# A change to a kernel

A Trainium2 kernel in raw Bass. Each change is traced through the code before it is run; then its result is given, and at the end why.

## The inputs

From the reference program:

~~~python
D_MODEL = 1024
BATCH = 1
SEQ = 128
DEPTH = 4
DEC_BATCH = 1
DEC_SEQ = 256
PAST_LEN = 128
GRID_W = 64
N_MIXERS = 3
N_GMLP_LAYERS = (DEPTH + 2) // 3
N_SSD_LAYERS = (DEPTH + 1) // 3
N_HGRN_LAYERS = DEPTH // 3
ALPHA = (2.0 * DEPTH) ** 0.25
BETA = (8.0 * DEPTH) ** -0.25
LN_EPS = 1e-5
GMLP_CHUNK = 128
GMLP_WIDTH = 2 * D_MODEL
GMLP_GROUPS = 8
GMLP_GROUP_DIM = GMLP_WIDTH // GMLP_GROUPS
SSD_INNER = 2 * D_MODEL
SSD_HEADDIM = 64
SSD_HEADS = SSD_INNER // SSD_HEADDIM
SSD_GROUPS = 4
SSD_STATE = 128
SSD_CONV = 3
SSD_CHUNK = 128
SSD_CONV_DIM = SSD_INNER + 2 * SSD_GROUPS * SSD_STATE
SSD_IN_DIM = SSD_INNER + SSD_CONV_DIM + 2 * SSD_HEADS
HGRN_HEADS = 8
HGRN_KDIM = 128
HGRN_VDIM = D_MODEL // HGRN_HEADS
HGRN_KW = HGRN_HEADS * HGRN_KDIM
HGRN_VW = HGRN_HEADS * HGRN_VDIM
HGRN_CHUNK = 64
HGRN_IN_DIM = 3 * HGRN_KW + 2 * HGRN_VW
N_EXPERTS = 16
N_EXPERT_GROUPS = 4
EXPERTS_PER_GROUP = N_EXPERTS // N_EXPERT_GROUPS
TOP_K = 2
D_EXPERT = 256
~~~

The reference program's inputs, by name, type and shape:

~~~text
x_prompt: float32 [1, 128, 1024]
x_sample: float32 [1, 256, 1024]
state_ssd: float32 [1, 1, 2, 32, 64, 128]
state_hgrn: float32 [1, 1, 2, 8, 128, 128]
c: float32 [1, 1024]
c_ctx: float32 [1024]
w_mod: float32 [4, 1024, 6144]
b_mod: float32 [4, 6144]
ln_g: float32 [4, 2, 1024]
ln_b: float32 [4, 2, 1024]
gmlp_w_in: float32 [2, 1024, 4096]
gmlp_ln_g: float32 [2, 2048]
gmlp_ln_b: float32 [2, 2048]
gmlp_w_s: float32 [2, 8, 128, 128]
gmlp_b_s: float32 [2, 8, 128]
gmlp_w_out: float32 [2, 2048, 1024]
ssd_w_in: float32 [1, 1024, 5184]
ssd_conv_w: float32 [1, 3, 3072]
ssd_conv_b: float32 [1, 3072]
ssd_dt_bias: float32 [1, 2, 32]
ssd_a_log: float32 [1, 2, 32]
ssd_d_skip: float32 [1, 32]
ssd_norm_g: float32 [1, 2048]
ssd_w_out: float32 [1, 2048, 1024]
hgrn_w_in: float32 [1, 1024, 5120]
hgrn_lb_logits: float32 [4, 2, 1024]
hgrn_norm_g: float32 [1, 128]
hgrn_w_out: float32 [1, 1024, 1024]
moe_w_router: float32 [1024, 16]
moe_b_router: float32 [16]
moe_w_gu: float32 [4, 16, 1024, 512]
moe_w_down: float32 [4, 16, 256, 1024]
~~~

## The kernel

This version passes the check below. Parts that the changes do not touch are left out, as marked.

~~~python
import math
from contextlib import ExitStack
import concourse.bass as bass
import numpy as np
from concourse import mybir
F32 = mybir.dt.float32
F32R = mybir.dt.float32r
U32 = mybir.dt.uint32
I32 = mybir.dt.int32
BF16 = mybir.dt.bfloat16
ALU = mybir.AluOpType
ACT = mybir.ActivationFunctionType
AX = mybir.AxisListType
P = 128
D = 1024
KD = D // P
# ... lines 17 to 23 left out
GW = 2 * D
# ... lines 25 to 32 left out
SUB = 1024
RAW = 4
RING = 8
SPL = 4
# ... lines 37 to 43 stand in the diff
COLS = [("bmod", DEPTH * 48), ("lng", DEPTH * 16), ("lnb", DEPTH * 16), ("glng", 32), ("glnb", 32),
        ("convw", 72), ("convb", 24), ("dskip", 16), ("sng", 16), ("lbl", 64), ("hng", 1), ("cond", 16),
        ("dtb", 64), ("alog", 64), ("brout", 16), ("gkey", NG), ("ekey", NE)]
COL, _at = {}, 0
# ... lines 48 to 51 left out
def moe_mods(l):
    n = MODC - 2 * MOD_GROUP
    return {j * STEPS // n: j for j in range(n)} if l + 1 < DEPTH else {}
def moe_order(l):
    mods, order = moe_mods(l), []
    for s in range(STEPS):
        order += [("A", s), ("B", s)] + ([("M", mods[s])] if s in mods else []) + ([("D", s - 1)] if s else [])
    return order + [("D", STEPS - 1)]
def stream_plan():
    places, rows, wide = {}, [], []
    def part(name, n, k=KD, w=False):
        for _ in range(n):
# ... lines 64 to 70 stand in the diff
        if kind == "gmlp":
            for c in range(8):
                part(("mod", 0), 0 if l else V_MODS[c], 0)
                part((l, "v"), 1)
            part((l, "u"), 8)
        elif kind == "ssd":
            part((l, "dt"), 1); part((l, "xs"), 12); part((l, "z"), 8)
        else:
            part((l, "q"), 4)
            for c in range(8):
                part(("mod", l), 1 if c < MOD_GROUP else 0, 0)
                part((l, "f"), 1)
            part((l, "i"), 4); part((l, "g"), 4)
            outs, k = 4, KD
        for c in range(outs):
            for owner, _ in out_mods(l, c, outs):
                part(("mod", owner), 1, 0)
            part((l, "out"), 1, k)
        for what, _ in moe_order(l):
            part(("mod", l + 1) if what == "M" else (l, what), 1, 0 if what == "M" else -1, True)
    return places, rows, ring_slots(wide)
def ring_slots(wide):
    slots, fills, before, held, count, narrow, i = [], [], [], {}, [0] * RING, 0, 0
# ... lines 94 to 106 left out
def out_mods(l, c, outs):
    todo = ([(l, MODC - MOD_GROUP + j) for j in range(MOD_GROUP)] if l % 3 < 2 else []) + \
           ([(l + 1, j) for j in range(MOD_GROUP)] if l + 1 < DEPTH else [])
# ... lines 110 to 117 left out
def trunk(nc, A, O):
    places, chunk_rows, (slot_of, fill_of, held_before) = stream_plan()
    NCHUNK = len(chunk_rows)
    NSUB = 2 * NCHUNK
    order_of = [s for s in range(NSUB) if chunk_rows[s // 2] > 0]
    nth = [0]
# ... lines 124 to 130 stand in the diff
        def sem(name):
            return ctx.enter_context(nc.semaphore(name))
        place = [0]
        limit = 53200 * 4
# ... lines 135 to 144 left out
        ring = at("ring", [P, RING, 2 * SUB], F32, place[0])
# ... lines 146 to 155 left out
        ident = fixed("ident", [P, P])
# ... lines 157 to 159 left out
        cond = fixed("cond_s", [P, KD, 2])
# ... lines 161 to 163 left out
        def ar(name, shape, dt=F32, kb=0.0):
            return at(name, shape, dt, AR + int(kb * KB))
# ... lines 166 to 174 left out
        AR = place[0]
        sq = ar("ln_sq", [P, KD, T], F32, 0)
        h32 = ar("h32", [P, KD, T], F32, 12)
# ... lines 178 to 183 stand in the diff
        gws = ar("gws", [P, 8, P], F32, 72)
        gu = ar("gu", [P, 4, T], F32, 76)
        gat = ar("gat", [P, T], F32, 82)
# ... lines 187 to 194 left out
        thi = at("thi", [P, NT, D], F32R, hoff)
        tlo = at("tlo", [P, NT, D], F32R, hoff + 4 * KD * T)
        iota = ar("iota", [P, NW * P], F32, 36)
        ohi = ar("ohi", [P, NW, D], F32R, 0)
        olo = ar("olo", [P, NW, D], F32R, 24)
# ... lines 200 to 248 left out
        hv = ar("hv", [P, NT, D], F32, 60)
# ... lines 250 to 264 left out
        hon = ar("hon", [P, 2, T], F32, 80)
        hsq = ar("hsq", [P, 2, T], F32, 84)
        ps = ctx.enter_context(nc.psum_tensor("ps", [P, 8, 512], F32))
        def bank(b):
# ... lines 269 to 275 stand in the diff
            group_ready rank_done slot_ready spread_ready gid_ready cw_ready cws_done cws_ready dslot_ready srow_done srow_ready
            gather_done xg_ready moe_used sg_ready hid_ready hidt_done hidt_ready ohi_ready olo_ready back_ready moe_done
            dve_step act_step pool_step out_done ssd_in gstat_done gstd_done dt_act dt_vec acs_done
            stage_ready conv_ready xbc_ready xpose_done xpose_read cb_done cb_read s0_in
# ... lines 280 to 284 left out
        S = {n: sem(n) for n in names}
# ... lines 286 to 289 left out
        def _(sp):
            def load(c, src):
                p = held_before[c]
                if p is None:
                    if slot_of[c] >= RAW:
# ... lines 295 to 300 stand in the diff
                    sp.wait_ge(S["moe_used"], used[p])
                fill(c, src)
            def fill(c, src):
                dst = ring[:, slot_of[c], :].rearrange("p (k n) -> p k n", k=src.shape[1])
                sp.dma_start(dst, src).then_inc(raw_in[slot_of[c]], 16)
            def run(name, start, end, view, lo=0):
                for j in range(start, end):
                    load(places[name][j], view[lo + j])
            def load_mod(l, q):
                load(places["mod", l][q], mview[l][q // MOD_GROUP][q % MOD_GROUP])
            def run_out(l, view):
                outs = len(places[l, "out"])
                for c in range(outs):
                    for owner, q in out_mods(l, c, outs):
                        load_mod(owner, q)
                    load(places[l, "out"][c], view[c])
            v8 = lambda w: w.rearrange("(k p) (c n) -> c p k n", p=P, n=2 * P)
            v16 = lambda w: w.rearrange("(k p) (c n) -> c p k n", p=P, n=P)
# ... lines 319 to 325 stand in the diff
                    sp.dma_start(ident[:, :], A["masks"][:, 0:P]).then_inc(S["x_in"], 16)
                    sp.dma_start(le0[:, :], A["masks"][:, P:2 * P]).then_inc(S["const_in"], 16)
                    sp.dma_start(wrt[:, :, :], A["w_router"].rearrange("(k p) e -> p k e", p=P)).then_inc(S["router_in"], 16)
            for l in range(DEPTH):
                kind = ("gmlp", "ssd", "hgrn")[l % 3]
                if kind == "gmlp":
                    g = l // 3
                    win = v8(A["gmlp_w_in"][g])
                    if l:
                        for c in range(EARLY):
                            load(places[l, "v"][c], win[8 + c])
                        sp.wait_ge(S["hl_ready"], 8 * (l + 1))
                    sp.dma_start(gws[:, :, :], A["gmlp_ws"][g]).then_inc(S["gmlp_in"], 16)
                    sp.dma_start(gbs[:, :, :], A["gmlp_bs"][g:g + 1, :].partition_broadcast(P)).then_inc(S["gmlp_in"], 16)
                    for c in range(EARLY if l else 0, 8):
                        for j in range(0 if l else V_MODS[c]):
                            load_mod(0, START_MODS + sum(V_MODS[:c]) + j)
                        load(places[l, "v"][c], win[8 + c])
                    run((l, "u"), 0, 8, win)
                    run_out(l, v16(A["gmlp_w_out"][g]))
                elif kind == "ssd":
# ... lines 347 to 350 left out
                    sp.wait_ge(S["hl_ready"], 8 * (l + 1))
                    sp.dma_start(tri[:, :, :], A["masks"][:, P:3 * P]).then_inc(S["ssd_in"], 16)
                    sp.dma_start(lim[:, :, :], A["masks"][:, 3 * P:5 * P]).then_inc(S["ssd_in"], 16)
# ... lines 354 to 356 left out
                    for g in range(SG_):
                        if g:
                            sp.wait_ge(S["y_read"], 6 * g)
                        else:
                            sp.wait_ge(S["acs_done"], 2)
                        sp.dma_start(s0[:, :, :], A["s_ssd"][:, :, g * 512:(g + 1) * 512].rearrange("d n c -> n d c")).then_inc(S["s0_in"], 16)
# ... lines 363 to 365 left out
                else:
                    w = v8(A["hgrn_w_in"][0])
                    run((l, "q"), 0, EARLY, w)
                    sp.wait_ge(S["hl_ready"], 8 * (l + 1))
                    sp.dma_start(lvl[:, :, :], A["levels"]).then_inc(S["hgrn_in"], 16)
                    sp.dma_start(hs0[:, :, :, :], A["s_hgrn"]).then_inc(S["hgrn_in"], 16)
                    run((l, "q"), EARLY, 4, w)
                    for c in range(8):
                        if c < MOD_GROUP:
                            load_mod(l, MODC - MOD_GROUP + c)
                        load(places[l, "f"][c], w[4 + c])
# ... lines 377 to 382 left out
                for what, j in moe_order(l):
                    if what == "M":
                        load_mod(l + 1, MOD_GROUP + j)
                        continue
                    w, e = divmod(j, EG)
                    if w >= NG and not first:
                        sp.wait_ge(S["gid_ready"], l + 1)
                        for i in range(NW - NG):
                            first[NG + i] = sp.value_load(gidx[0:1, i:i + 1], min_val=0, max_val=NE - EG)
                    one = slice(w * EG + e, w * EG + e + 1) if w < NG else bass.ds(first[w] + e, 1)
                    load(places[l, what][j], dn[one][0] if what == "D" else gu_[one][0][int(what == "B")])
            sp.wait_ge(S["x_ready"], 8 * (2 * DEPTH + 1))
            sp.dma_start(O["y_t"], x[:, :, :]).then_inc(S["out_done"], 16)
            sp.wait_ge(S["out_done"], 16)
            sp.wait_ge(S["st_out"], 16 * 2 * SG_)
            for d in range(2):
                sp.wait_ge(hst_out[d], 16 * HH)
        def sb(name, j=0):
            part = places[name]
            return 2 * part[j // 2] + j % 2 if j < 2 * len(part) else 2 * part[-1] + 2 + j - 2 * len(part)
# ... lines 403 to 412 left out
        def act_ssd(act, l, feed):
            for j in range(24):
# ... lines 415 to 428 left out
                act.wait_ge(S["sub_done"], nth[s] + 1)
# ... lines 430 to 432 left out
                act.activation(stg[:, j % 2, LC + 3:T + 3], ps[:, j % 4, LC:T], ACT.Copy).then_inc(S["stage_ready"], 1)
# ... lines 434 to 439 left out
            for n in range(15):
# ... lines 441 to 443 left out
                act.activation(dst, ps[:, 4 + n % 4, :], ACT.Copy).then_inc(S["xpose_read"], 1)
            for g in range(SG_):
                act.wait_ge(S["cb_done"], g + 1)
                act.activation(cb[:, :, :].rearrange("p t n -> p (t n)"), bank(6 + g % 2), ACT.Copy).then_inc(S["cb_read"], 1)
                for d in range(2):
                    act.wait_ge(S["st_done"], 4 * g + d + 1)
                    act.activation(sce[0][:, d, :, :].rearrange("p a b -> p (a b)"), ps[:, 4 + d, :], ACT.Copy).then_inc(S["stout_read"], 1)
# ... lines 451 to 453 left out
                for u in range(6 * g, 6 * g + 6):
# ... lines 455 to 468 left out
                    if z_pair(u) is not None:
                        act.wait_ge(S["sub_done"], nth[sb((l, "z"), z_pair(u) + 1)] + 1)
                        act.activation(ps[:, 4:6, 0:T], ps[:, 4:6, 0:T], ACT.Silu).then_inc(S["z_act"], 2)
            for j in range(17):
                if j % 2 == 0 and j < 8:
                    feed(sb((l, "z"), SCAN_Z + j // 2) + 3)
                if j % 2 == 0 and 2 <= j < 10:
                    f = SCAN_Z + j // 2 - 1
                    act.wait_ge(S["sub_done"], nth[sb((l, "z"), f)] + 1)
# ... lines 478 to 480 left out
                if j:
# ... lines 482 to 486 left out
                    act.activation(syh[:, j - 1, :], sgy[:, (j - 1) % 2, :], ACT.Copy).then_inc(S["syh_ready"], 1)
# ... lines 488 to 509 left out
        def pe_ssd(pe, l, claim, release, full, by_token, out_tiles):
            s = sb((l, "dt"))
            pe.wait_ge(S["lo_ready"], nth[s] + 2)
# ... lines 513 to 522 left out
            ins.then_inc(S["sub_done"], 2)
            for j in range(24):
                s = sb((l, "xs"), j)
                pe.wait_ge(S["lo_ready"], nth[s] + 1)
# ... lines 527 to 564 left out
            for g in range(SG_):
# ... lines 566 to 582 left out
                for u in range(6 * g, 6 * g + 6):
# ... lines 584 to 601 left out
                    if z_of(u) is not None:
                        f = z_of(u)
                        s = sb((l, "z"), f)
                        pe.wait_ge(S["lo_ready"], nth[s] + 1)
# ... lines 606 to 614 left out
            for j in range(16):
                if j % 2 == 0 and j < 8:
                    f = SCAN_Z + j // 2
                    s = sb((l, "z"), f)
                    pe.wait_ge(S["lo_ready"], nth[s] + 1)
# ... lines 620 to 626 left out
        def dve_ssd(dve, l, link, start_residual, residual, out_chunk_mods, mod_take):
            w3 = lambda n: dtw[:, n, :].rearrange("p (t h) -> p t h", t=NT)
            dve.wait_ge(S["sub_done"], nth[sb((l, "dt"))] + 2)
# ... lines 630 to 739 left out
            for m in range(KD):
                out_chunk_mods(l, m, 1)
                dve.wait_ge(S["sub_done"], nth[sb((l, "out"), 2 * m + 1)] + 1)
# ... lines 743 to 746 left out
        def act_hgrn(act, l, feed):
# ... lines 748 to 750 left out
            for j in range(8):
                s = sb((l, "q"), j)
                feed(s + 3)
                act.wait_ge(S["sub_done"], nth[s] + 1)
                act.activation(hq[:, j, :], bank(j % 4), ACT.Copy).then_inc(S["q_evac"], 1)
            for j in range(16):
                s = sb((l, "f"), j)
                feed(s + 3)
                act.wait_ge(S["sub_done"], nth[s] + 1)
                act.activation(hk[:, j // 8, j % 8, :], bank(j % 4), ACT.Sigmoid).then_inc(S["f_act"], 1)
            for c in range(4):
                s = sb((l, "i"), 2 * c)
                feed(s + 3)
                act.wait_ge(S["sub_done"], nth[s] + 2)
# ... lines 765 to 771 left out
            for h in range(HH):
# ... lines 773 to 780 left out
                if h:
                    act.wait_ge(S["o_done"], h)
                    act.activation(hq[:, h - 1, :], bank(2 + (h - 1) % 2), ACT.Copy).then_inc(S["o_read"], 1)
# ... lines 784 to 790 left out
                for j in range(2):
# ... lines 792 to 794 left out
                    act.activation(hsto[j][:, :], ps[:, 6 + j, 0:P], ACT.Copy).then_inc(S["stout_read"], 1)
                    act.wait_ge(S["stout_read"], 2 * SG_ + 2 * h + j + 1)
                    act.dma_start(O["n_hgrn"][:, j, h, :], hsto[j][:, :]).then_inc(hst_out[j], 16)
                for j in range(LEVELS):
                    n = LEVELS * h + j
                    act.wait_ge(S["u_sub"], n + 1)
                    act.wait_ge(S["w_sub"], n + 1)
                    act.activation(uw_at(h, j + 1)[:, :, :], uw_at(h, j + 1)[:, :, :], ACT.Exp).then_inc(S["u_exp"], 1)
            act.wait_ge(S["o_done"], HH)
            act.activation(hq[:, HH - 1, :], bank(2 + (HH - 1) % 2), ACT.Copy).then_inc(S["o_read"], 1)
# ... lines 805 to 821 left out
            for j in range(9):
                if j < 8:
                    s = sb((l, "g"), j)
                    feed(s + 3)
                    act.wait_ge(S["sub_done"], nth[s] + 1)
# ... lines 827 to 829 left out
                if j:
                    act.wait_ge(S["hon_ready"], j)
                    act.activation(hoh[:, j - 1, :], hon[:, (j - 1) % 2, :], ACT.Copy).then_inc(S["hoh_ready"], 1)
# ... lines 833 to 845 left out
        def pool_hgrn(pool, l, feed):
# ... lines 847 to 852 left out
            for h in range(HH):
# ... lines 854 to 856 left out
                for j in range(LEVELS + 1):
                    if j < LEVELS:
# ... lines 859 to 863 left out
                        pool.tensor_tensor(W[:, :, 0, :], G[:, :, 0, :], rg, ALU.subtract).then_inc(S["w_sub"], 1)
                    if j:
                        pool.wait_ge(S["u_exp"], LEVELS * h + j)
                        W = uw_at(h, j)[:, 1, :]
                        pool.tensor_tensor(W, W, hq[:, h, :], ALU.mult).then_inc(S["wq_ready"], 1)
# ... lines 869 to 872 left out
        def pe_hgrn(pe, l, claim, release, full, by_token, out_tiles, mod_sum):
            for part, n, name in (("q", 8, "q_evac"), ("f", 16, "f_act")):
                for j in range(n):
                    s = sb((l, part), j)
                    pe.wait_ge(S["lo_ready"], nth[s] + 1)
# ... lines 878 to 881 left out
            for c in range(4):
                s = sb((l, "i"), 2 * c)
                pe.wait_ge(S["lo_ready"], nth[s] + 2)
# ... lines 885 to 892 left out
            pe.wait_ge(S["mod_read"], 6 * l + 6)
            pe.wait_ge(S["hgrn_in"], 32)
            for h in range(HH):
# ... lines 896 to 904 left out
                for j in range(4):
# ... lines 906 to 909 left out
                    pe.transpose(ps[:, 4 + n % 2, 0:P], hkh[:, n % 2, :], ident[:, :]).then_inc(S["khT_done"], 1)
# ... lines 911 to 913 left out
                for j in range(LEVELS + 1):
                    n = (LEVELS + 1) * h + j
                    pe.wait_ge(S["uw_ready"], n + 1)
                    if j:
                        pe.wait_ge(S["wq_ready"], LEVELS * h + j)
# ... lines 919 to 940 left out
            def g_tile(j):
                s = sb((l, "g"), j)
                pe.wait_ge(S["lo_ready"], nth[s] + 1)
# ... lines 944 to 957 left out
        def dve_hgrn(dve, l, link, start_residual, residual, out_chunk_mods, mod_take, mod_chunk):
# ... lines 959 to 1062 left out
            for m in range(KD):
                out_chunk_mods(l, m, 2)
                dve.wait_ge(S["sub_done"], nth[sb((l, "out"), m)] + 1)
# ... lines 1066 to 1068 left out
        def split_waits(eng, n):
            c = order_of[n] // 2
            chunk_in(eng, c)
            if n >= SPL:
                eng.wait_ge(S["sub_done"], n - SPL + 1)
            for l in range(DEPTH - 1):
                if n == nth[end_of_experts(l)]:
                    eng.wait_ge(S["moe_used"], used[places[l, "D"][-1]])
                    eng.wait_ge(S["mac_step"], 4 * (mod_at.index(places["mod", l + 1][MODC - MOD_GROUP - 1]) + 1))
        def chunk_in(eng, c):
            eng.wait_ge(raw_in[slot_of[c]], 16 * fill_of[c])
# ... lines 1080 to 1093 left out
        def _(act):
            chain = Chain(act, S["act_step"])
            fed = [0]
            def high(n):
                s0 = order_of[n]
                split_waits(act, n)
                act.activation(split_sub(whi, s0), raw_sub(s0), ACT.Copy).then_inc(S["hi_ready"], 1)
            def feed(upto):
                first = min(upto - SPL + 1, NSUB)
                while fed[0] <= min(nth[first] + SPL - 1, nth[NSUB] - 1) and order_of[fed[0]] // 2 < first // 2 + RAW:
                    high(fed[0])
                    fed[0] += 1
            def layer_norm(q, last=False):
# ... lines 1107 to 1112 left out
                for k in range(KD):
# ... lines 1114 to 1116 left out
                    if w and not last:
                        act.wait_ge(S["h32_ready"], 8 * (q + 1) + k + 1)
                        act.activation(hh[:, k, :], h32[:, k, :], ACT.Copy).then_inc(S["hh_ready"], 1)
            def gmlp(l):
                u = l // 3
                for c in range(8):
                    s = sb((l, "v"), 2 * c)
                    feed(s + 3)
                    act.wait_ge(S["sub_done"], nth[s] + 2)
# ... lines 1126 to 1131 left out
                def product_high(j):
                    act.wait_ge(S["s32_ready"], 16 * u + j + 1)
                    act.activation(gsh[:, j, :], gs32[:, j % 2, :], ACT.Copy).then_inc(S["sh_ready"], 1)
                for j in range(16):
                    s = sb((l, "u"), j)
                    feed(s + 3)
                    act.wait_ge(S["sub_done"], nth[s] + 1)
# ... lines 1139 to 1148 left out
            def experts(l):
                n0 = STEPS * l
                def tokens_high(i):
                    act.wait_ge(S["tok_done"], 6 * l + i + 1)
                    act.activation(thi[:, i % NT, (i // NT) * 512:(i // NT) * 512 + 512], ps[:, i % 4, :], ACT.Copy).then_inc(S["thi_ready"], 1)
                def hidden_over(s):
                    act.wait_ge(S["hidt_done"], n0 + s + 1)
                    if s >= 2:
                        act.wait_ge(S["moe_used"], used[places[l, "D"][s - 2]])
                    act.activation(hidt[:, s % 2, :, :].rearrange("p a n -> p (a n)"), ps[:, 2, (s % 2) * DE:(s % 2 + 1) * DE],
                                   ACT.Copy).then_inc(S["hidt_ready"], 1)
                def window_high(w):
                    act.wait_ge(S["moe_used"], used[places[l, "D"][EG * w + EG - 1]])
                    for h in range(2):
                        act.activation(ohi[:, w, 512 * h:512 * h + 512], ps[:, OUT_BANKS[w % 2][h], :], ACT.Copy).then_inc(S["ohi_ready"], 1)
# ... lines 1164 to 1169 left out
                for k in range(KD):
                    act.wait_ge(S["gather_done"], 16 * l + 2 * k + 1)
                    act.activation(xg[:, 0:NG, k, :], ps[:, 2 * (k % 2), :].rearrange("p (w n) -> p w n", n=P), ACT.Copy).then_inc(S["xg_ready"], 1)
                    act.wait_ge(S["gather_done"], 16 * l + 2 * k + 2)
                    act.activation(xg[:, NG:NW, k, :], ps[:, 2 * (k % 2) + 1, 0:(NW - NG) * P].rearrange("p (w n) -> p w n", n=P),
                                   ACT.Copy).then_inc(S["xg_ready"], 1)
                for s in range(STEPS):
                    if s:
                        hidden_over(s - 1)
                    act.wait_ge(S["moe_used"], used[places[l, "B"][s]])
                    if s >= 2:
                        act.wait_ge(S["hid_ready"], n0 + s - 1)
                    act.activation(sg[:, s % 2, :], ps[:, s % 2, 0:DE], ACT.Silu).then_inc(S["sg_ready"], 1)
                    if s and s % EG == 0:
                        window_high(s // EG - 1)
                hidden_over(STEPS - 1)
# ... lines 1186 to 1191 stand in the diff
            feed(sb((0, "v")) + 3)
            for l in range(DEPTH):
                if l % 3 == 0:
                    gmlp(l)
                elif l % 3 == 1:
# ... lines 1197 to 1205 left out
        def _(pool):
            chain = Chain(pool, S["pool_step"])
            fed = [0]
            def low(n):
                s0 = order_of[n]
                pool.wait_ge(S["hi_ready"], n + 1)
                pool.tensor_tensor(split_sub(wlo, s0), raw_sub(s0), split_sub(whi, s0).bitcast(F32),
                                   ALU.subtract).then_inc(S["lo_ready"], 1)
            def feed(upto):
                first = min(upto - SPL + 1, NSUB)
                while fed[0] <= min(nth[first] + SPL - 1, nth[NSUB] - 1) and order_of[fed[0]] // 2 < first // 2 + RAW:
                    low(fed[0])
                    fed[0] += 1
# ... lines 1219 to 1230 left out
            def experts(l):
                pool.wait_ge(S["sub_done"], nth[2 * places[l, "out"][-1] + 2])
# ... lines 1233 to 1235 left out
            pool.memset(mean_d[:, :], 1.0 / D)
            pool.memset(ones_b[:, :], 1.0)
            pool.iota(gbase[:, :], [[P, NG]], base=0, channel_multiplier=0, allow_small_or_imprecise_dtypes=True)
# ... lines 1239 to 1244 stand in the diff
            pool.wait_ge(S["const_in"], 16)
            pool.tensor_tensor(below[:, :], le0[:, :], ident[:, :], ALU.subtract).then_inc(S["below_set"], 1)
            for l in range(DEPTH):
                if l % 3 == 0:
                    gmlp(l)
                elif l % 3 == 1:
# ... lines 1251 to 1259 left out
        def _(pe):
            release = {}
            def claim(b, name, value):
                if b in release:
                    pe.wait_ge(*release[b])
                release[b] = (S[name], value)
# ... lines 1266 to 1269 left out
            def full(s0, out, rhi, rlo, k0=0, first=True, last=True, arrives=None):
                for k in range(KD):
                    w = slice(k * P, (k + 1) * P)
# ... lines 1273 to 1276 left out
                ins.then_inc(S["sub_done"], 1)
            def by_token(s0, outs, arrives=None):
                pair = lambda w, k: w[:, nth[s0] % SPL:nth[s0] % SPL + 2, k * P:(k + 1) * P]
                outs = [o.rearrange("p (a n) -> p a n", a=2) for o in outs]
                for k in range(KD):
                    if arrives is not None:
                        pe.wait_ge(S["hl_ready"], 8 * arrives + k + 1)
                    for t in range(NT):
                        tk = slice(t * P, (t + 1) * P)
                        pe.matmul(outs[t], hh[:, k, tk], pair(whi, k), start=(k == 0), stop=False)
                        pe.matmul(outs[t], hl[:, k, tk], pair(whi, k), start=False, stop=False)
# ... lines 1288 to 1299 stand in the diff
                if k == 0:
                    claim(6, "diff_ready", 4 * q + 4)
                ins = pe.matmul(bank(6), mean_d[:, :], y[:, k, :], start=(k == 0), stop=(k == KD - 1))
                if k == KD - 1:
                    ins.then_inc(S["mean_done"], 1)
            def variance(q):
                claim(5, "std_ready", q + 1)
# ... lines 1307 to 1310 left out
            def out_tiles(l, rhi, rlo, halves, ready, count):
                q = 2 * l
                for m in range(KD):
                    claim(m % 4, "y_ready", 8 * q + m + 1)
                    for h in range(halves):
                        s = sb((l, "out"), halves * m + h)
                        pe.wait_ge(S["lo_ready"], nth[s] + 1)
                        full(s, bank(m % 4), rhi, rlo, 8 * h, h == 0, h == halves - 1, None if m else (ready, count + 8 * h))
                    for group in sums_after(l, m):
                        mod_sum(group)
# ... lines 1321 to 1323 left out
            def gmlp(l):
                u = l // 3
                for c in range(8):
                    s = sb((l, "v"), 2 * c)
                    pe.wait_ge(S["lo_ready"], nth[s] + 2)
# ... lines 1329 to 1336 stand in the diff
                    for t in range(NT):
                        ins = pe.matmul(ps[:, 4 + j % 2, t * P:(t + 1) * P], gv[:, t, j * P:(j + 1) * P], gws[:, j // 2, :],
                                        start=True, stop=True)
                    ins.then_inc(S["mix_done"], 1)
                for j in range(16):
                    s = sb((l, "u"), j)
                    pe.wait_ge(S["lo_ready"], nth[s] + 1)
                    claim(j % 4, "u_evac", 16 * u + j + 1)
                    full(s, bank(j % 4), hh, hl)
                    if j == 0:
                        pe.wait_ge(S["gmlp_in"], 32 * (u + 1))
                        for h in range(2):
                            claim(6 + h, "rows_read", 2 * u + h + 1)
                            if h:
                                pe.wait_ge(S["mod_read"], 6 * l + 5)
# ... lines 1352 to 1360 left out
            def experts(l):
                n0, q, mods = STEPS * l, 2 * l + 1, moe_mods(l)
                for t in range(NT):
                    claim(4 + t, "route_ready", l + 1)
                def to_tokens(half):
                    for t in range(NT):
                        i = NT * half + t
                        claim(i % 4, "tlo_ready", 2 * NT * l + i + 1)
                        for k in range(4):
                            ins = pe.transpose(ps[:, i % 4, k * P:(k + 1) * P], h32[:, 4 * half + k, toks(t)], ident[:, :])
# ... lines 1371 to 1384 left out
                claim(4, "slot_ready", l + 1)
# ... lines 1386 to 1393 left out
                for k in range(KD):
                    for part, (a, b) in enumerate(((0, NG * P), (NG * P, NW * P))):
                        at_bank = 2 * (k % 2) + part
                        claim(at_bank, "xg_ready", 16 * l + 2 * k + part + 1)
# ... lines 1398 to 1403 left out
                claim(5, "cws_ready", l + 1)
# ... lines 1405 to 1410 left out
                claim(6, "srow_ready", l + 1)
                pe.matmul(bank(6), ones[:, :], dslot[:, :, :].rearrange("p t n -> p (t n)"), start=True, stop=True).then_inc(S["srow_done"], 1)
                def whole(what, s, k):
                    c = places[l, what][s]
                    return ring[:, slot_of[c], :].rearrange("p (k n) -> p k n", k=k)
                def hidden_over(s):
                    pe.wait_ge(S["hid_ready"], n0 + s + 1)
                    if s == 0:
                        claim(2, "hidt_ready", n0 + STEPS)
                    elif s >= 2:
                        pe.wait_ge(S["hidt_ready"], n0 + s - 1)
                    for i in range(2):
                        ins = pe.transpose(ps[:, 2, (s % 2) * DE + i * P:(s % 2) * DE + (i + 1) * P], hid[:, s % 2, i * P:(i + 1) * P], ident[:, :])
                    ins.then_inc(S["hidt_done"], 1)
                def gate_up(s):
                    w, e = divmod(s, EG)
                    claim(s % 2, "hid_ready", n0 + s + 1)
                    for k in range(KD):
                        what = "AB"[k // 4]
                        if k % 4 == 0:
                            chunk_in(pe, places[l, what][s])
# ... lines 1432 to 1436 left out
                def down(s):
                    w, e = divmod(s, EG)
                    chunk_in(pe, places[l, "D"][s])
                    pe.wait_ge(S["hidt_ready"], n0 + s + 1)
                    if e == 0:
                        for h in range(2):
                            claim(OUT_BANKS[w % 2][h], "olo_ready", 2 * (NW * l + w) + h + 1)
                    for k in range(2):
                        for h in range(2):
                            ins = pe.matmul(ps[:, OUT_BANKS[w % 2][h], :], hidt[:, s % 2, k, :], whole("D", s, 2)[:, k, 512 * h:512 * h + 512],
# ... lines 1447 to 1450 left out
                for s in range(STEPS):
                    gate_up(s)
                    if s:
                        down(s - 1)
                        if s - 1 in mods and mods[s - 1] % MOD_GROUP == MOD_GROUP - 1:
                            mod_sum(6 * (l + 1) + 1 + mods[s - 1] // MOD_GROUP)
# ... lines 1457 to 1459 left out
                for m in range(KD):
                    claim(m % 3, "y_ready", 8 * q + m + 1)
# ... lines 1462 to 1465 left out
                        ins = pe.matmul(bank(m % 3), olo[:, w, m * P:(m + 1) * P], back[:, w, :], start=False, stop=(w == NW - 1))
                    ins.then_inc(S["moe_done"], 1)
                    if m:
# ... lines 1469 to 1476 stand in the diff
                elif l % 3 == 1:
                    pe_ssd(pe, l, claim, release, full, by_token, out_tiles)
                else:
                    pe_hgrn(pe, l, claim, release, full, by_token, out_tiles, mod_sum)
                variance(2 * l)
                experts(l)
                variance(2 * l + 1)
        @block.vector
        def _(dve):
# ... lines 1486 to 1492 stand in the diff
                    dve.wait_ge(S["cond_ready"], 1)
                elif q == 0:
                    dve.wait_ge(S["mod_summed"], m // MOD_GROUP)
                for k in range(2):
                    for v in range(2):
                        by = cond[:, 2 * q + k, v:v + 1]
# ... lines 1499 to 1505 stand in the diff
            def mod_take(group):
                l, g = divmod(group, 6)
                dve.wait_ge(S["mod_summed"], group + 1)
                dve.tensor_tensor(mods[:, l % 2, 8 * g:8 * g + 8, :], ps[:, 7, 0:16].rearrange("p (j c) -> p j c", c=2),
                                  c_("bmod", 48 * l + 8 * g, 8).unsqueeze(2).to_broadcast([P, 8, 2]), ALU.add).then_inc(S["mod_read"], 1)
# ... lines 1511 to 1514 left out
            def prepare_scale(l, which):
                par, sc, sh = (l % 2, 32, 24) if which == 0 else ((l + 1) % 2, 8, 0)
                dve.wait_ge(S["mod_read"], 6 * l + 5 + (6 if which else 0))
# ... lines 1518 to 1543 left out
            def start_residual(q):
                dve.wait_ge(S["x_ready"], 8 * (q + 1))
                dve.wait_ge(S["mod_read"], 6 * (q // 2) + 5)
# ... lines 1547 to 1552 left out
            def gmlp(l):
                u = l // 3
                if l == 0:
                    for m in range(START_MODS, START_MODS + sum(V_MODS)):
                        mod_chunk(m)
                        if m % MOD_GROUP == MOD_GROUP - 1:
                            mod_take(m // MOD_GROUP)
# ... lines 1560 to 1592 left out
                for m in range(KD):
                    out_chunk_mods(l, m, 1)
                    dve.wait_ge(S["sub_done"], nth[sb((l, "out"), 2 * m + 1)] + 1)
# ... lines 1596 to 1663 left out
            def tokens_low(l, i):
                dve.wait_ge(S["thi_ready"], 2 * NT * l + i + 1)
                a = slice((i // NT) * 512, (i // NT) * 512 + 512)
                dve.tensor_tensor(tlo[:, i % NT, a], ps[:, i % 4, :], thi[:, i % NT, a].bitcast(F32), ALU.subtract).then_inc(S["tlo_ready"], 1)
            def experts(l):
                n0, mods = STEPS * l, moe_mods(l)
                last_of = lambda s: s in mods and mods[s] % MOD_GROUP == MOD_GROUP - 1
# ... lines 1671 to 1684 left out
                for s in range(STEPS):
# ... lines 1686 to 1693 left out
                    if last_of(s - 2):
                        mod_take(6 * (l + 1) + 1 + mods[s - 2] // MOD_GROUP)
                    if s in mods:
                        mod_chunk(MODC * (l + 1) + MOD_GROUP + mods[s])
                    if 3 * EG + 2 <= s < 3 * EG + 2 + NW:
                        i = s - 3 * EG - 2
                        if i == 0:
                            dve.wait_ge(S["srow_ready"], l + 1)
                            dve.wait_ge(S["moe_used"], used[places[l, "B"][3 * EG - 1]])
                        dve.tensor_scalar(back[:, i, :], srow[:, :], pcol[:, i:i + 1], None, ALU.is_equal).then_inc(S["back_ready"], 1)
                for s in range(STEPS, STEPS + 2):
                    if last_of(s - 2):
                        mod_take(6 * (l + 1) + 1 + mods[s - 2] // MOD_GROUP)
                window_low(NW - 1)
                dve.wait_ge(S["moe_used"], used[places[l, "D"][STEPS - 1]])
                start_residual(2 * l + 1)
# ... lines 1710 to 1722 stand in the diff
            for k in range(KD):
                modulate(x, k)
            for l in range(DEPTH):
                if l % 3 == 0:
                    gmlp(l)
                elif l % 3 == 1:
                    dve_ssd(dve, l, link, start_residual, residual, out_chunk_mods, mod_take)
                else:
                    dve_hgrn(dve, l, link, start_residual, residual, out_chunk_mods, mod_take, mod_chunk)
# ... lines 1732 to 1743 left out
        same = (i[:, None] // (2 * h)) == (i[None, :] // (2 * h))
# ... lines 1745 to 1747 left out
def positions():
    grid_w, quarter = 64, D // 4
# ... lines 1750 to 1753 left out
    ar, ac = r[:, None] * freq[None, :], col[:, None] * freq[None, :]
    pos = np.concatenate([np.sin(ar), np.cos(ar), np.sin(ac), np.cos(ac)], -1).astype(np.float32)
    return np.ascontiguousarray(pos.T.reshape(KD, P, LS).transpose(1, 0, 2))
def kernel(**inputs):
# ... lines 1758 to 1760 left out
    tiles = lambda a: a.reshape(-1, P).T
# ... lines 1762 to 1764 left out
    cond = np.stack([f["c_ctx"].reshape(KD, P), f["c"].reshape(KD, P)], 1)
    columns = [tiles(f["b_mod"]), tiles(f["ln_g"]), tiles(f["ln_b"]), tiles(f["gmlp_ln_g"]), tiles(f["gmlp_ln_b"]),
               tiles(f["ssd_conv_w"]), tiles(f["ssd_conv_b"]), tiles(np.repeat(f["ssd_d_skip"], SP_, 1)),
               tiles(f["ssd_norm_g"]), tiles(f["hgrn_lb_logits"]), tiles(f["hgrn_norm_g"]), tiles(cond),
# ... lines 1769 to 1796 left out
~~~

## The check

Each version is built for the chip and then run in the instruction-level simulator with its race detector on. The run must end, and the outputs must be finite and agree with the reference within bounds. A version can fail by a data race, a semaphore race, a deadlock, NaN or inf, wrong values, a read of memory that it has not written, or a refusal by the build. The simulator fills memory that was never written with NaN and refuses most reads of bytes that still belong to an earlier tile.

## Change 1, to the kernel above

~~~diff
--- before.py
+++ after.py
@@ -37,7 +37,8 @@
 MODC = 6 * D // 256
 MOD_GROUP = MODC // 6
 START_MODS = 2 * MOD_GROUP
-V_MODS = (2,) * 6 + (0,) * 2
+V_MODS = (0,) + (2,) * 6 + (0,)
+PE_GROUPS = (1,)
 EARLY = 3
 NW = 6
 STEPS = NW * EG
@@ -64,7 +65,10 @@
             places.setdefault(name, []).append(len(rows))
             rows.append(k)
             wide.append(w)
-    part(("mod", 0), START_MODS, 0)
+    for _ in range(MOD_GROUP):
+        part(("mod", 0), 1, 0)
+        part("mod by PE", 1, -2)
+    places["mod", 0] += places["mod by PE"]
     for l in range(DEPTH):
         kind = ("gmlp", "ssd", "hgrn")[l % 3]
         outs, k = 8, 16
@@ -124,7 +128,9 @@
     for s in range(NSUB):
         nth.append(nth[-1] + (chunk_rows[s // 2] > 0))
     mod_at = [c for c in range(NCHUNK) if chunk_rows[c] == 0]
-    whole_at = [c for c in range(NCHUNK) if chunk_rows[c] < 0]
+    pe_mod_at = [c for c in range(NCHUNK) if chunk_rows[c] == -2]
+    group_of_mac = lambda group: group - sum(1 for g in PE_GROUPS if g < group)
+    whole_at = [c for c in range(NCHUNK) if chunk_rows[c] == -1]
     used = {c: n + 1 for n, c in enumerate(whole_at)}
     ctx = ExitStack()
     with ctx:
@@ -178,6 +184,7 @@
         std = ar("ln_std", [P, T], F32, 84)
         rstd = ar("ln_rstd", [P, T], F32, 86)
         macc = ar("macc", [P, 2, D], F32, 76)
+        mrow = ar("mrow", [P, D], F32, 84)
         gv = ar("gv", [P, NT, GW], F32, 0)
         gsh = ar("gsh", [P, 16, T], F32R, 24)
         gsl = ar("gsl", [P, 16, T], F32R, 48)
@@ -269,7 +276,7 @@
             return ps[:, b, 0:T]
         raw_in = [sem(f"raw_in{i}") for i in range(RING)]
         hst_out = [sem(f"hst_out{d}") for d in range(2)]
-        names = """cols_in x_in consts_set hi_ready lo_ready sub_done w_sub wq_ready mac_step mod_summed mod_read cond_ready
+        names = """cols_in x_in consts_set hi_ready lo_ready sub_done w_sub wq_ready mac_step pe_mod_used mod_row mod_summed mod_read cond_ready
             h32_ready hh_ready hl_ready y_ready mean_done diff_ready sq_ready var_done std_ready norm_ready x_ready
             v_evac v_norm u_evac rows_done rows_read mix_done a_ready s32_ready sh_ready sl_ready gmlp_in
             router_in router_done route_ready const_in below_set iota_ready tok_done thi_ready tlo_ready
@@ -295,6 +302,8 @@
                         sp.wait_ge(S["sub_done"], nth[2 * c])
                 elif chunk_rows[p] > 0:
                     sp.wait_ge(S["sub_done"], nth[2 * p] + 2)
+                elif chunk_rows[p] == -2:
+                    sp.wait_ge(S["pe_mod_used"], pe_mod_at.index(p) + 1)
                 elif chunk_rows[p] == 0:
                     sp.wait_ge(S["mac_step"], 4 * (mod_at.index(p) + 1))
                 else:
@@ -319,7 +328,7 @@
             sp.dma_start(cols[:, :], A["cols"]).then_inc(S["cols_in"], 16)
             mview = [A["w_mod"][l].rearrange("(q k p) (g n) -> g q p k n", p=P, k=2, n=D) for l in range(DEPTH)]
             for j in range(START_MODS):
-                load_mod(0, j)
+                load_mod(0, j // 2 + MOD_GROUP * (j % 2))
                 if j == 3:
                     sp.dma_start(x[:, :, :], A["x_t"]).then_inc(S["x_in"], 16)
                     sp.dma_start(h32[:, :, 0:LS], A["pos_t"]).then_inc(S["x_in"], 16)
@@ -1186,6 +1195,11 @@
                 window_high(NW - 1)
             act.wait_ge(S["cols_in"], 16)
             act.activation(cond[:, :, :].rearrange("p k c -> p (k c)"), c_("cond", 0, 16), ACT.Silu).then_inc(S["cond_ready"], 1)
+            act.wait_ge(S["pe_mod_used"], MOD_GROUP)
+            for h in range(2):
+                ins = act.activation(mrow[0:2, 512 * h:512 * h + 512], ps[32 * h:32 * h + 2, 6, :], ACT.Copy)
+            ins.then_inc(S["mod_row"], 1)
+            feed(sb((0, "v")) + 1)
             for k in range(KD):
                 act.wait_ge(S["h32_ready"], k + 1)
                 act.activation(hh[:, k, :], h32[:, k, :], ACT.Copy).then_inc(S["hh_ready"], 1)
@@ -1239,6 +1253,7 @@
             pool.iota(gover[:, :], [[-P, NG]], base=(NG - 1) * P, channel_multiplier=0, allow_small_or_imprecise_dtypes=True)
             pool.iota(pcol[:, :], [[P, NW]], base=0, channel_multiplier=1, allow_small_or_imprecise_dtypes=True)
             pool.memset(eps[:, :], EPS).then_inc(S["consts_set"], 1)
+            feed(sb((0, "v")) + 1)
             hidden_low(0)
             feed(sb((0, "v")) + 3)
             pool.wait_ge(S["x_in"], 48)
@@ -1288,12 +1303,28 @@
                         ins = pe.matmul(outs[t], hh[:, k, tk], pair(wlo, k), start=False, stop=(k == KD - 1))
                 ins.then_inc(S["sub_done"], 2)
             def mod_sum(group):
-                pe.wait_ge(S["mac_step"], 16 * (group + 1))
+                pe.wait_ge(S["mac_step"], 16 * (group_of_mac(group) + 1))
                 claim(7, "mod_read", group + 1)
                 for j in range(KD):
                     for v in range(2):
                         ins = pe.matmul(ps[:, 7, 2 * j + v:2 * j + v + 1], macc[:, v, j * P:(j + 1) * P], ones[:, 0:1],
                                         start=True, stop=True)
+                ins.then_inc(S["mod_summed"], 1)
+            def mod_product(l, q, b):
+                c = places["mod", l][q]
+                chunk_in(pe, c)
+                w = ring[:, slot_of[c], :].rearrange("p (k n) -> p k n", k=2)
+                for k in range(2):
+                    at_k = 2 * (q % MOD_GROUP) + k
+                    for h in range(2):
+                        ins = pe.matmul(ps[32 * h:32 * h + 2, b, :], cond[:, at_k, :], w[:, k, 512 * h:512 * h + 512],
+                                        start=(at_k == 0), stop=(at_k == KD - 1))
+                ins.then_inc(S["pe_mod_used"], 1)
+            def mod_turn(group):
+                pe.wait_ge(S["mod_row"], PE_GROUPS.index(group) + 1)
+                claim(7, "mod_read", group + 1)
+                for j in range(KD):
+                    ins = pe.transpose(ps[:, 7, 2 * j:2 * j + 2], mrow[0:2, j * P:(j + 1) * P], ident[0:2, 0:2])
                 ins.then_inc(S["mod_summed"], 1)
             def mean_step(q, k):
                 pe.wait_ge(S["y_ready"], 8 * q + k + 1)
@@ -1329,8 +1360,8 @@
                     for t in range(NT):
                         claim(3 * (c % 2) + t, "v_evac", 8 * u + c + 1)
                     by_token(s, [ps[:, 3 * (c % 2) + t, 0:256] for t in range(NT)], None if c else l)
-                    if l == 0 and c in (1, 3, 5):
-                        mod_sum(2 + c // 2)
+                    if l == 0 and c in (2, 4, 6):
+                        mod_sum(1 + c // 2)
                 def mix(j):
                     pe.wait_ge(S["v_norm"], 3 * u + 3)
                     claim(4 + j % 2, "a_ready", 16 * u + j + 1)
@@ -1469,8 +1500,13 @@
                         mean_step(q, m - 1)
                 mean_step(q, KD - 1)
             pe.wait_ge(S["consts_set"], 1)
+            pe.wait_ge(S["cond_ready"], 1)
+            claim(6, "mod_row", 1)
+            for j in range(MOD_GROUP):
+                mod_product(0, MOD_GROUP + j, 6)
+            pe.wait_ge(S["x_in"], 48)
             mod_sum(0)
-            mod_sum(1)
+            mod_turn(1)
             for l in range(DEPTH):
                 if l % 3 == 0:
                     gmlp(l)
@@ -1486,7 +1522,8 @@
             chain = Chain(dve, S["dve_step"])
             link = chain.link
             def mod_chunk(m):
-                c, q = mod_at[m], m % MOD_GROUP
+                q, steps = m % MOD_GROUP, 4 * (MOD_GROUP * group_of_mac(m // MOD_GROUP) + m % MOD_GROUP)
+                c = mod_at[steps // 4]
                 chunk_in(dve, c)
                 w = ring[:, slot_of[c], :].rearrange("p (k n) -> p k n", k=2)
                 if m == 0:
@@ -1499,7 +1536,7 @@
                         if q == 0 and k == 0:
                             ins = dve.tensor_scalar(macc[:, v, :], w[:, k, :], by, None, ALU.mult)
                         else:
-                            dve.wait_ge(S["mac_step"], 4 * m + 2 * k + v - 1)
+                            dve.wait_ge(S["mac_step"], steps + 2 * k + v - 1)
                             ins = dve.scalar_tensor_tensor(out=macc[:, v, :], in0=w[:, k, :], scalar=by, in1=macc[:, v, :],
                                                            op0=ALU.mult, op1=ALU.add)
                         ins.then_inc(S["mac_step"], 1)
@@ -1710,13 +1747,13 @@
                 for m in range(KD):
                     dve.wait_ge(S["moe_done"], 8 * l + m + 1)
                     residual(l, m, bank(m % 3), 40)
-            for m in range(START_MODS):
+            for m in range(MOD_GROUP):
                 mod_chunk(m)
-                if m % MOD_GROUP == MOD_GROUP - 1:
-                    mod_take(m // MOD_GROUP)
-            dve.wait_ge(S["mod_read"], 2)
             dve.wait_ge(S["x_in"], 48)
             dve.tensor_tensor(x[:, :, LC:T], x[:, :, LC:T], h32[:, :, 0:LS], ALU.add).then_inc(S["x_ready"], 8)
+            mod_take(0)
+            mod_take(1)
+            dve.wait_ge(S["mod_read"], 2)
             dve.wait_ge(S["x_ready"], 8)
             link(dve.tensor_scalar(cmod[:, 0, :, :], mods[:, 0, 8:16, :], 1.0, None, ALU.add))
             link(dve.tensor_copy(cmod[:, 1, :, :], mods[:, 0, 0:8, :]))
~~~

### Trace

1. The diff, in order.
- `V_MODS` becomes (0,2,2,2,2,2,2,0), and `PE_GROUPS = (1,)` is new.
- `stream_plan` interleaves four `("mod", 0)` chunks with four `"mod by PE"` chunks whose row count is -2, then joins the lists.
- `pe_mod_at` and `group_of_mac` are new, and `whole_at` narrows to -1.
- `mrow` takes arena 84 to 88 KB.
- Semaphores `pe_mod_used` and `mod_row` are new.
- SP gains a release branch for -2 and a new load order.
- ACT copies bank 6 into `mrow`, and ACT and Pool each gain an early `feed`.
- PE gains `mod_product` (bank 6) and `mod_turn` (bank 7), and the `mod_sum` calls move to c = 2, 4, 6.
- DVE counts steps by mac group, and its start sequence is reordered.

2. Chunk numbering. The first `("mod", 0)` chunks are 0, 2, 4, 6 and the PE chunks are 1, 3, 5, 7. After `+=`, `places["mod", 0]` is [0,2,4,6,1,3,5,7]. SP uses `j // 2 + MOD_GROUP * (j % 2)`, so q = 0,4,1,5,2,6,3,7, which addresses chunks 0 to 7 in order. `mview[0][q // 4][q % 4]` gives group 0 or 1 and the right row block. Later parts append from index 8, where `START_MODS + sum(V_MODS[:c]) + j` starts. The sum is still 12, so m = 8..19.

3. Does every reused slot wait for its true reader? Narrow chunks fit four slots. Chunk 4 waits for `mac_step` 4, chunk 5 for `pe_mod_used` 1, chunk 6 for `mac_step` 8, chunk 7 for `pe_mod_used` 2. `mod_at` begins 0,2,4,6, so `mod_at.index(2)+1` is 2 and gives 8. Row count -2 stays out of `used`, so the MoE counts do not shift.

4. DVE counts. For m = 3, steps = 12 and c = `mod_at[3]` = 6. For m = 8, `group_of_mac(2)` = 1, steps = 16 and c = `mod_at[4]` = 9. For m = 20, group 5 maps to 4 and the index is 16. For m = 24, group 6 maps to 5 and the index is 20, which equals the 24 - 4 mac chunks of layer 0. The self wait `steps + 2 * k + v - 1` at q = 1, k = v = 0 is 15 + 4*(group offset) in the same form as before: it covers the last write of `macc[:, 0]` and leaves only the v = 1 write open. `mod_sum(2)` waits for 32, which is eight mac chunks. These agree.

5. `mod_product` arithmetic. Stationary `cond[:, at_k, :]` is [128, 2] and the moving operand is [128, 512] fp32. The output is two partitions of one full bank. `at_k` runs 0..7, starting at 0 and stopping at 7. The two halves sit in bank 6 at partitions 0 and 32. Could the second `start` clear the first half's bits? The Trainium skill's PSUM page gives the zero region as bank × written quadrants, and groups in different quadrants are independent. It also allows different column tiles to use one bank. Start partition 32 is a legal column tile.

6. `mrow` content. ACT waits for `pe_mod_used` 4, so all matmuls have ended. It copies ps[0:2] to columns 0..511 and ps[32:34] to 512..1023, with quadrant-aligned starts and fp32. ACT's queue is strict FIFO per the skill, and `mod_row` is put on the second copy, the pattern the Pool constants also use. `mod_turn` transposes [2,128] with `ident[0:2, 0:2]` into columns 2j, 2j+1 of bank 7, so eight blocks fill 0:16 in the (j c) layout that `mod_take` reads. Partitions 2 and above of `mrow` are never read.

7. First writes before reads. `ident` comes by the third `x_in` DMA, and PE waits for 48. `cond` is covered by `cond_ready`, and `ones` by `consts_set`. `bmod` arrives with `cols_in`, which `cond_ready` implies on DVE through m = 0.

8. Bank ownership. Bank 6 is claimed with `mod_row` 1, so the next claim of 6 waits for ACT's copies. Bank 7: `mod_sum(0)` sets `mod_read` 1, and `mod_turn(1)` waits for it. DVE then does `mod_take(0)` and `mod_take(1)` in order. `by_token` uses banks 0..5 only.

9. Does the start hang? PE needs chunks 1,3,5,7. Chunk 7 follows chunk 6, which needs DVE's second chunk, and DVE depends only on `cond_ready`. The three `x_in` DMAs are issued at j = 3, before any slot wait. ACT's new `feed` has first = 14, `nth` = 0 and chunk limit 11. Order entries 0,1 are chunk 8, while entry 2 is chunk 11, so exactly two are fed. Chunk 8 waits for `mac_step` 12. The later `feed(+3)` raises the limit to 12 and takes chunk 11. Pool's copy of the loop matches; its `low` waits only for `hi_ready`. No cycle.

10. Does the v stage hang? Mods 9,10 precede v1 = 11; 12,13 precede v2 = 14; 15,16 precede v3 = 17; 18,19 precede v4 = 20. m = 12 (chunk 15) waits for `mod_summed` 3, produced after v2. v2 needs chunk 14, which waits for chunk 10, that is m = 9. Before that sum SP needs nothing from m = 12: chunk 17 waits for 13, and chunk 19 waits for 15. `mod_sum(3)` after v4 needs chunks 15,16,18,19, all ahead of 20. Group 4 repeats this with 21,22,24,25 before v6 = 26. ACT at c = 3 wants chunk 20, released by 16 (m = 13), after v2. It closes.

11. Moved x addition. It now stands ahead of the two `mod_take` calls and needs only `x_in`. `modulate` overwrites `h32` later, after `x_ready` 8. The scale copies still wait for `mod_read` 2.

12. Does `mrow` overlap live data? `macc` ends at 84. `std` (84) and `rstd` (86) overlap it, but their first use follows PE's `var_done`, later on PE's in-order stream than `mod_turn`. The address of `gbs` is left out. Its layer 0 DMA has no wait after chunk 7, so an overlap would race with ACT's write. The printed lines show none. The arena's end is also left out, though `hsq` already reaches 87 KB.

13. Weighing. Slots, step counts, banks and start order all agree. The riskiest new access is PE's read of `mrow`, closed by `pe.wait_ge(S["mod_row"], ...)`, with the unseen `gbs` placement the remaining doubt. The forecast is a pass.

Verdict before the run: it passes the check (chance of passing: 77 in 100).

### Result

The version passed the check. It also gave the right result on a Trainium2 chip.

## Why change 1 passed

A near version failed with a data race:

~~~text
PsumBankConflict: PSUM bank conflict (core 0): PE WRITE(ps) and the earlier PE WRITE(ps) both use PSUM bank 7, partitions 0-31, and nothing orders them: the earlier instruction is PE instruction #20 and engine PE is only synchronized with PE instructions through #16. PSUM collision: two Tensor Engine matmuls from different row tiles (stationary operands at SBUF partitions 0 and 32, tiling mode 32x128) write the same PSUM bank quadrant (partitions 0-127 and 0-127) without ordering. The PE array runs different row tiles of one tiling mode concurrently; on trn2 this is NRT error 1004 (PSUM_COLLISION) at 4 or more fp32 columns per matmul and silently wrong sums at 1-2 columns.
[cut]
~~~

From that version to this one:

~~~diff
--- before.py
+++ after.py
@@ -131,5 +131,5 @@
     pe_mod_at = [c for c in range(NCHUNK) if chunk_rows[c] == -2]
     group_of_mac = lambda group: group - sum(1 for g in PE_GROUPS if g < group)
-    whole_at = [c for c in range(NCHUNK) if chunk_rows[c] < 0]
+    whole_at = [c for c in range(NCHUNK) if chunk_rows[c] == -1]
     used = {c: n + 1 for n, c in enumerate(whole_at)}
     ctx = ExitStack()
@@ -185,5 +185,5 @@
         rstd = ar("ln_rstd", [P, T], F32, 86)
         macc = ar("macc", [P, 2, D], F32, 76)
-        mrow = ar("mrow", [P, 512], F32, 84)
+        mrow = ar("mrow", [P, D], F32, 84)
         gv = ar("gv", [P, NT, GW], F32, 0)
         gsh = ar("gsh", [P, 16, T], F32R, 24)
@@ -1198,5 +1198,5 @@
             act.wait_ge(S["pe_mod_used"], MOD_GROUP)
             for h in range(2):
-                ins = act.activation(mrow[32 * h:32 * h + 2, :], ps[32 * h:32 * h + 2, 6, :], ACT.Copy)
+                ins = act.activation(mrow[0:2, 512 * h:512 * h + 512], ps[32 * h:32 * h + 2, 6, :], ACT.Copy)
             ins.then_inc(S["mod_row"], 1)
             feed(sb((0, "v")) + 1)
@@ -1325,6 +1325,5 @@
                 claim(7, "mod_read", group + 1)
                 for j in range(KD):
-                    r = slice(32 * (j // 4), 32 * (j // 4) + 2)
-                    ins = pe.transpose(ps[:, 7, 2 * j:2 * j + 2], mrow[r, (j % 4) * P:(j % 4 + 1) * P], ident[r, r])
+                    ins = pe.transpose(ps[:, 7, 2 * j:2 * j + 2], mrow[0:2, j * P:(j + 1) * P], ident[0:2, 0:2])
                 ins.then_inc(S["mod_summed"], 1)
             def mean_step(q, k):
@@ -1507,6 +1506,6 @@
                 mod_product(0, MOD_GROUP + j, 6)
             pe.wait_ge(S["x_in"], 48)
+            mod_sum(0)
             mod_turn(1)
-            mod_sum(0)
             for l in range(DEPTH):
                 if l % 3 == 0:
@@ -1753,6 +1752,6 @@
             dve.wait_ge(S["x_in"], 48)
             dve.tensor_tensor(x[:, :, LC:T], x[:, :, LC:T], h32[:, :, 0:LS], ALU.add).then_inc(S["x_ready"], 8)
+            mod_take(0)
             mod_take(1)
-            mod_take(0)
             dve.wait_ge(S["mod_read"], 2)
             dve.wait_ge(S["x_ready"], 8)
~~~

The easiest place to break was the set of eight transposes that `mod_turn` writes into bank 7 without ordering among them. In this version each reads `mrow[0:2, j * P:(j + 1) * P]` and `ident[0:2, 0:2]`. All operands start at partition 0, so every transpose uses the same row tile. ACT makes that possible by moving `ps[32:34, 6, :]` to columns 512 to 1023 of partitions 0 and 1.

The near version kept the halves apart with `r = slice(32 * (j // 4), 32 * (j // 4) + 2)`. From j = 4 the operands started at partition 32, and the message names stationary operands "at SBUF partitions 0 and 32" on bank 7. The pair is likely j = 3 and j = 4: `mod_product` issues 16 matmuls, which fits "synchronized ... through #16", and #20 is then the fourth transpose.

The deciding rule is in the message and in the skill's PSUM page: different row tiles of one tiling mode may not write one bank quadrant unordered. The two halves in bank 6 are different column tiles of one row tile, which is allowed.

The near version's order `mod_turn(1)` before `mod_sum(0)` looks like a separate cycle: PE waits for `mod_read` 2, while `mod_take(1)` waits for `mod_summed` 2 (not run). Here `mod_sum(0)` and `mod_take(0)` come first.

The trace in hindsight. No step isolates the deciding fact. Step 6 describes the copies to partitions 0 and 1 and quotes `ident[0:2, 0:2]`, but never asks whether the transposes share a row tile; step 5 asks a tile question for bank 6 only. Step 8 does close the bank 7 handover.

Step 4 is false in "15 + 4*(group offset)". At q = 1, k = v = 0, `steps - 1` is 16 times `group_of_mac` plus 3, thus 3 for m = 1. Its conclusion that only the v = 1 write stays open is right.

Steps 3, 9 and 10 rest on the left-out `ring_slots` body. Step 12 left the places of `gbs` and the arena's end open; the pass settles both for the race and space checks.

To carry over. When a change feeds unordered transposes or matmuls into one PSUM bank from small slices, check the start partition of every stationary operand: different row tiles of one tiling mode in one bank quadrant collide, while different column tiles of one row tile do not.
